# A change to a kernel

A Trainium2 kernel in raw Bass. Each change is traced through the code before it is run; then its result is given, and at the end why.

## The inputs

From the reference program:

~~~python
D_MODEL = 1024
BATCH = 1
SEQ = 2048
DEPTH = 1
CHUNK = 64
ROPE_THETA = 10000.0
EPS = 1e-6
NEG_INF = -1e30
ATT_HEAD_DIM = 64
ATT_WIDTH = D_MODEL // 2
ATT_HEADS = ATT_WIDTH // ATT_HEAD_DIM
ATT_KV_HEADS = ATT_HEADS // 4
ATT_GROUP = ATT_HEADS // ATT_KV_HEADS
KV_WIDTH = ATT_KV_HEADS * ATT_HEAD_DIM
WINDOW = 128
WINDOW_CHUNKS = WINDOW // CHUNK
WIN_KEYS = WINDOW_CHUNKS * CHUNK
HGRN_WIDTH = D_MODEL - ATT_WIDTH
HGRN_EXPAND = 128
HGRN_HEADS = HGRN_WIDTH // HGRN_EXPAND
HGRN_HEAD_K = HGRN_EXPAND
HGRN_HEAD_V = HGRN_WIDTH // HGRN_HEADS
D_MIX = ATT_WIDTH + HGRN_WIDTH
_IN_SIZES = (ATT_WIDTH, KV_WIDTH, KV_WIDTH, ATT_WIDTH,
             HGRN_WIDTH, HGRN_WIDTH, HGRN_WIDTH, HGRN_WIDTH)
P_IN = int(sum(_IN_SIZES))
SPLIT_POINTS = tuple(int(v) for v in np.cumsum(_IN_SIZES)[:-1])
kernel_name = "hybrid_swa_sink_hgrn2_block"
_drawn_inputs = setup_inputs
def setup_inputs(seed: int = 0) -> dict:
    key = jax.random.key(seed)
    ks = jax.random.split(key, 8)
    x = jax.random.normal(ks[0], (BATCH, SEQ, D_MODEL), jnp.float32)
    w_norm_pre = 1.0 + 0.01 * jax.random.normal(ks[1], (DEPTH, D_MODEL), jnp.float32)
    w_in = jax.random.normal(ks[2], (DEPTH, D_MODEL, P_IN), jnp.float32) * D_MODEL ** -0.5
    attn_sinks = 0.5 * jax.random.normal(ks[3], (DEPTH, ATT_HEADS), jnp.float32)
    hgrn_lb = 0.1 * jax.random.normal(ks[4], (DEPTH + 1, HGRN_WIDTH), jnp.float32)
    hgrn_norm = 1.0 + 0.01 * jax.random.normal(ks[5], (DEPTH, HGRN_HEAD_V), jnp.float32)
    w_out = jax.random.normal(ks[6], (DEPTH, D_MIX, D_MODEL), jnp.float32) * D_MIX ** -0.5
    w_norm_post = 1.0 + 0.01 * jax.random.normal(ks[7], (DEPTH, D_MODEL), jnp.float32)
    return {"x": x, "w_norm_pre": w_norm_pre, "w_in": w_in, "attn_sinks": attn_sinks,
            "hgrn_lb": hgrn_lb, "hgrn_norm": hgrn_norm, "w_out": w_out,
            "w_norm_post": w_norm_post}
def setup_inputs(seed=0):
    import zlib
    import numpy as np
    out = dict(_drawn_inputs(seed))
    spreads = {}
    factors = {'w_norm_pre': 3.397, 'attn_sinks': 64.0, 'hgrn_norm': 37.797, 'w_norm_post': 46.243}
    for name, (base, spread) in spreads.items():
        noise = np.random.default_rng([zlib.crc32(name.encode()), seed]).standard_normal(out[name].shape)
        drawn = base * np.exp(spread * noise) if base else spread * noise
        out[name] = __import__('jax').numpy.asarray(drawn.astype(out[name].dtype))
    for name, factor in factors.items():
        out[name] = (out[name] * factor).astype(out[name].dtype)
    return out
~~~

## The kernel

This version passes the check below. Parts that the changes do not touch are left out, as marked.

~~~python
import math
from contextlib import ExitStack
import numpy as np
import concourse.bass as bass
from concourse import mybir
FP32 = mybir.dt.float32
FP32R = mybir.dt.float32r
INT32 = mybir.dt.int32
ALU = mybir.AluOpType
ACT = mybir.ActivationFunctionType
AX = mybir.AxisListType
P = 128
SEQ, D_MODEL = 2048, 1024
N = 512
TILES = SEQ // N
KT = D_MODEL // P
CHUNK = 64
CHUNKS = N // CHUNK
PAIRS = N // P
HEADS = 4
QT = 4
# ... lines 22 to 25 left out
K_TILE, V_TILE = 0, 1
Q0, Z0 = 2, 2 + QT
H0 = Z0 + QT
OUT0 = H0 + 4 * HEADS
WT = OUT0 + KT
ROPE_TILES = [K_TILE] + [Q0 + j for j in range(QT)]
RAW_SLOTS = 4
SPLIT_SLOT = [s for r in (4, 4, 4, 4, 4, 4, 4, 3, 3) for s in range(r)]
SPLIT_SLOT = SPLIT_SLOT * (TILES - 1) + [w % 4 for w in range(WT)]
assert len(SPLIT_SLOT) == TILES * WT and OUT0 == 26
SCORES0 = Z0 + 3
PAIR0 = H0 + 3
XSQ = [s for s in range(PAIR0 + 3, OUT0) if (s - 1 - H0) % 4 != 0][:KT]
# ... lines 39 to 42 left out
def forget(h):
    return H0 + 4 * h
def query(h):
    return H0 + 4 * h + 1
def value(h):
    return H0 + 4 * h + 2
def gate(h):
    return H0 + 4 * h + 3
def before(i):
    return next((j for j in range(i - 1, -1, -1) if SPLIT_SLOT[j] == SPLIT_SLOT[i]), None)
# ... lines 53 to 61 stand in the diff
Y_POOL = (0, 2)
class Count:
    def __init__(self, sem, per_tile):
        self.sem, self.per_tile = sem, per_tile
    def start(self, engine):
        engine.sem_inc(self.sem, self.per_tile)
    def after(self, tile, i):
        assert -self.per_tile <= i < self.per_tile
        return tile * self.per_tile + (self.per_tile + i + 1)
def hybrid_block(nc, x, x_rows, weights, cos, sin, vectors, w_post, squares, out, kept):
    ctx = ExitStack()
    with ctx:
        def sb(name, shape, dt=FP32):
            return ctx.enter_context(nc.sbuf_tensor(name, [P] + shape, dt))
        def sem(name):
            return ctx.enter_context(nc.semaphore(name))
        x_in = sb("x_in", [KT, N])
        h_hi, h_lo = sb("h_hi", [KT, N], FP32R), sb("h_lo", [KT, N], FP32R)
        mix_hi, mix_lo = sb("mix_hi", [KT, N], FP32R), sb("mix_lo", [KT, N], FP32R)
        w_raw = sb("w_raw", [RAW_SLOTS, KT, P])
        w_hi, w_lo = (sb(n, [max(SPLIT_SLOT) + 1, KT, P], FP32R) for n in ("w_hi", "w_lo"))
        q_gate = sb("q_gate", [2 * QT, N])
        queries = q_gate[:, 0:QT, :].rearrange("p q n -> p (q n)").rearrange(
            "p (h c j n) -> p h c j n", h=2, c=CHUNKS, j=2)
        k_t = sb("k_t", [2, CHUNK + N])
        v_t = sb("v_t", [CHUNK + N])
        cos_t, sin_t = sb("cos_t", [N]), sb("sin_t", [N])
        f_a, f_b, f_c, f_d = (sb(f"f_{c}", [N]) for c in "abcd")
        g_a, g_b = sb("g_a", [N]), sb("g_b", [N])
        q_mid, k_mid = sb("q_mid", [N]), sb("k_mid", [N])
        v_r, z_r, h_mix = sb("v_r", [N]), sb("z_r", [N]), sb("h_mix", [N])
        probs = sb("probs", [2, 4, P])
        probs_t = sb("probs_t", [N])
        v_tok = sb("v_tok", [P])
        kv_tok = sb("kv_tok", [2, N])
        a_t = sb("a_t", [N])
        carry = sb("carry", [HEADS, P])
        read_state = sb("read_state", [PAIRS, P])
        x_sq, x_acc, x_scale = sb("x_sq", [N]), sb("x_acc", [N]), sb("x_scale", [N])
        reset = sb("reset", [N])
# ... lines 102 to 106 left out
        w_post_t = sb("w_post_t", [2, N])
# ... lines 108 to 125 left out
        bank = [ctx.enter_context(nc.psum_tensor(f"bank{i}", [P, N], FP32)) for i in range(8)]
        score_b, probs_b, att_b, tok_b, pair_b = bank[3:]
        def acc(w):
            return bank[w % 3]
        y_bank = (score_b, bank[2], bank[0], bank[1]), (probs_b, att_b, tok_b, pair_b)
        x_quarter = [sem(f"x_quarter{k}") for k in range(0, KT, 2)]
        tables_loaded, x_head = sem("tables_loaded"), sem("x_head")
# ... lines 133 to 139 stand in the diff
            return Count(sem(name), per_tile)
        tile_done = count("tile_done", WT - 2)
        x_summed, y_done = count("x_summed", 1), count("y_done", 8)
# ... lines 143 to 149 stand in the diff
        k_ready, v_ready, o_squared, o_rstd = (count(n, HEADS) for n in ("k_ready", "v_ready", "o_squared", "o_rstd"))
        mixa_hi, mixh_hi = count("mixa_hi", QT), count("mixh_hi", HEADS)
        x_squared, h_hi_done = count("x_squared", KT), count("h_hi_done", KT)
        y_squared, x_rstd, y_rstd = count("y_squared", 8), count("x_rstd", 1), count("y_rstd", 4)
        act_step = count("act_step", 2 * (QT + HEADS) + 2 * HEADS + HEADS + 1 + 4)
        tile_read = count("tile_read", OUT0)
        roped = count("roped", len(ROPE_TILES))
        gate_arg = count("gate_arg", QT + HEADS)
        f_gate, f_scan = count("f_gate", HEADS), count("f_scan", HEADS)
        a_masked, state_done, o_gated, head_mixed = (count(n, HEADS) for n in ("a_masked", "state_done", "o_gated", "head_mixed"))
        m_sub, p_inv, gated = (count(n, CHUNKS) for n in ("m_sub", "p_inv", "gated"))
        h_lo_done = count("h_lo_done", KT)
        gate_done = count("gate_done", QT + HEADS)
        f_arg, f_d_scaled = count("f_arg", HEADS), count("f_d_scaled", HEADS)
        y_read, y_biased, finished = count("y_read", 8), count("y_biased", 1), count("finished", 8 - len(Y_POOL))
        dve_step = count("dve_step", 1 + len(ROPE_TILES) + CHUNKS * 4 + HEADS * 8)
        dve_setup, lb_step = sem("dve_setup"), sem("lb_step")
        act_setup, sum_step, vec_loaded = sem("act_setup"), sem("sum_step"), sem("vec_loaded")
        lo_split = count("lo_split", WT)
        k_mid_done, o_low = count("k_mid_done", HEADS), count("o_low", HEADS)
        p_normed = count("p_normed", CHUNKS)
        mixa_lo, mixh_lo = count("mixa_lo", QT), count("mixh_lo", HEADS)
        x_added = count("x_added", KT - 1)
        y_scaled, finished_pool = count("y_scaled", 2), count("finished_pool", 2)
        pool_setup = sem("pool_setup")
        def loaded(sems, uses, tile, i, n=1):
            return (sems, tile * (16 * n * uses) + 16 * n * (i + 1))
        def wait_raw(engine, i):
            engine.wait_ge(w_loaded[i % RAW_SLOTS], 16 * (i // RAW_SLOTS + 1))
        def uses(slot, start, end):
            return SPLIT_SLOT[start:end].count(slot)
        def wait_saved(engine, i):
            slot = SPLIT_SLOT[i]
            engine.wait_ge(w_saved[slot], 32 * uses(slot, LATE, min(i, FRESH)))
        def wait_slot(engine, i):
# ... lines 185 to 189 left out
            else:
                engine.wait_ge(tile_done.sem, tile_done.after(tile, v - (v > OUT0 + 3)))
        def wait_split(engine, tile, w):
            slot, i = SPLIT_SLOT[tile * WT + w], tile * WT + w
            if i < FRESH:
                engine.wait_ge(lo_split.sem, lo_split.after(tile, w))
            else:
                engine.wait_ge(w_ready[slot], 32 * uses(slot, FRESH, i + 1))
# ... lines 198 to 205 left out
        def _(sp):
            def load_x(tile, k):
                if k == 0:
                    sp.wait_ge(h_lo_done.sem, h_lo_done.after(tile - 1, -1))
                    sp.wait_ge(x_squared.sem, x_squared.after(tile - 1, -1))
                    sp.wait_ge(finished.sem, finished.after(tile - 2, -1))
                    sp.wait_ge(finished_pool.sem, finished_pool.after(tile - 2, -1))
                sp.dma_start(x_in[:, k:k + 2, :],
                             x[bass.ts(tile, P), k * N:(k + 2) * N].rearrange("p (k n) -> p k n", n=N)).then_inc(x_quarter[k // 2], 16)
            def load_raw(i):
                if i >= RAW_SLOTS:
                    sp.wait_ge(lo_split.sem, lo_split.after(0, 0) + i - RAW_SLOTS)
# ... lines 218 to 220 left out
            def save_split(i):
                w, slot = i % WT, SPLIT_SLOT[i]
                sp.wait_ge(lo_split.sem, lo_split.after(0, 0) + i)
# ... lines 224 to 226 left out
            def load_split(tile, w):
                slot = SPLIT_SLOT[tile * WT + w]
                wait_slot(sp, tile * WT + w)
                wait_saved(sp, tile * WT + w)
# ... lines 231 to 233 left out
            def load_tables(t):
                sp.wait_ge(roped.sem, roped.after(t - 1, -1))
                sp.dma_start(cos_t[:, :], cos[bass.ts(t, P), :]).then_inc(tables_loaded, 16)
                sp.dma_start(sin_t[:, :], sin[bass.ts(t, P), :]).then_inc(tables_loaded, 16)
            def load_residual(t, half):
                k = half * KT // 2
                if t + 1 < TILES:
                    sp.wait_ge(h_lo_done.sem, h_lo_done.after(t + 1, k + KT // 2 - 1))
                else:
                    sp.wait_ge(h_lo_done.sem, h_lo_done.after(t, -1))
                    sp.wait_ge(x_squared.sem, x_squared.after(t, -1))
                    sp.wait_ge(finished.sem, finished.after(t - 1, -1))
                    sp.wait_ge(finished_pool.sem, finished_pool.after(t - 1, -1))
                sp.dma_start(x_in[:, k:k + KT // 2, :].rearrange("p (b h) n -> p b (h n)", h=2),
                             x_rows[bass.ds(t * N + half * 2 * P, 2 * P), :].rearrange("(b p) f -> p b f", p=P)).then_inc(res_loaded, 16)
            sp.dma_start(vec[:, :], vectors).then_inc(vec_loaded, 16)
            sp.dma_start(x_in[:, 0, :], x[0:P, 0:N]).then_inc(x_head, 16)
            load_raw(0)
            sp.dma_start(x_in[:, 1, :], x[0:P, N:2 * N]).then_inc(x_quarter[0], 16)
            for k in range(2, KT, 2):
                if k == 4:
                    load_raw(1)
                sp.dma_start(x_in[:, k:k + 2, :], x[0:P, k * N:(k + 2) * N].rearrange("p (k n) -> p k n", n=N)).then_inc(x_quarter[k // 2], 16)
            for t in range(TILES):
                for w in range(WT):
                    i = t * WT + w
                    if FIRST_SPLIT <= i < FRESH:
                        load_raw(i)
                    if LATE + RAW_SLOTS <= i < FRESH + RAW_SLOTS:
                        save_split(i - RAW_SLOTS)
                    if i >= FRESH:
                        load_split(t, w)
                    if t == 0 and w == RAW_SLOTS:
                        load_tables(0)
                    if w - H0 in range(0, KT, 2) and t + 1 < TILES:
                        load_x(t + 1, w - H0)
                    if w == OUT0 and t + 1 < TILES:
                        load_tables(t + 1)
                    if w == WT - 3:
# ... lines 273 to 278 stand in the diff
        def _(pe):
            for c in (tile_done, x_summed, y_done, scored, turned, weighed, k_turned, v_turned, a_done, u_done, o_done, o_summed):
                c.start(pe)
            def sum_x(tile):
                pe.wait_ge(y_read.sem, y_read.after(tile, -4))
                pe.wait_ge(x_added.sem, x_added.after(tile, KT - 2))
                pe.matmul(probs_b[:, :], ones, x_acc[:, :], start=True, stop=True).then_inc(x_summed.sem, 1)
            def products(t, w, m, last):
                k, part = m // 3, m % 3
                s = SPLIT_SLOT[t * WT + w]
                stationary, moving = ((w_hi, h_hi), (w_lo, h_hi), (w_hi, h_lo))[part]
                mm = pe.matmul(acc(w)[:, :], stationary[:, s, k, :], moving[:, k, :],
                               start=(m == 0), stop=(m == 3 * KT - 1), skip_group_check=True)
                if last:
                    mm.then_inc(tile_done.sem, 1)
            def out_product(t, half, k, b, part):
                w = OUT0 + 4 * half + k // 2
                mix, weight = ((mix_hi, w_hi), (mix_lo, w_hi), (mix_hi, w_lo))[part]
                mm = pe.matmul(y_bank[half][b][:, :], mix[:, k, b * P:(b + 1) * P],
                               weight[:, SPLIT_SLOT[t * WT + w], (k % 2) * 4:(k % 2) * 4 + 4, :].rearrange("p a m -> p (a m)"),
# ... lines 299 to 302 left out
            def scores(t, c):
                if c == 0:
                    pe.wait_ge(roped.sem, roped.after(t, QT))
# ... lines 306 to 320 left out
            def weigh(t, c):
                pe.wait_ge(p_turned.sem, p_turned.after(t, c))
# ... lines 323 to 326 left out
            def head_turn(t, h):
                pe.wait_ge(k_mid_done.sem, k_mid_done.after(t, h))
# ... lines 329 to 332 left out
                pe.wait_ge(tile_read.sem, tile_read.after(t, value(h)))
# ... lines 334 to 337 left out
            def head_products(t, h):
                pe.wait_ge(v_ready.sem, v_ready.after(t, h))
# ... lines 340 to 342 left out
                pe.wait_ge(k_ready.sem, k_ready.after(t, h))
# ... lines 344 to 360 left out
            def between(t, w, m):
                c = w - SCORES0
                if w == XSUM and m == (0 if t else 8):
                    pe.wait_ge(stored[1], 32)
# ... lines 365 to 384 left out
            for t in range(TILES):
                if t == 0:
                    for w, k, part in ENTRY:
                        if k == 0 and part == 0:
                            pe.wait_ge(y_read.sem, y_read.after(0, (2, 3)[w] - 8))
                            pe.wait_ge(hi_split.sem, hi_split.after(0, w))
# ... lines 391 to 397 left out
                for w in range(0 if t else V_TILE + 1, OUT0):
# ... lines 399 to 401 left out
                    else:
                        pe.wait_ge(tile_read.sem, tile_read.after(t, w - 3))
# ... lines 404 to 411 left out
                for i, (k, b) in enumerate(order):
                    for part in range(3):
# ... lines 414 to 416 left out
                        if part == 0 and k == 0 and b:
                            pe.wait_ge(tile_read.sem, tile_read.after(t, OUT0 - 4 + b))
# ... lines 419 to 421 left out
                    if i % 8 == 7:
                        mm.then_inc(tile_done.sem, 1)
# ... lines 424 to 427 left out
                if t + 1 < TILES:
                    for w in range(4):
# ... lines 430 to 434 left out
                        if w < 3:
                            mm.then_inc(tile_done.sem, 1)
                else:
                    for b, k in LAST:
                        if b == 0 and k % 2 == 0:
                            wait_split(pe, t, OUT0 + 4 + k // 2)
                        for part in range(3):
# ... lines 442 to 448 stand in the diff
            for i in range(2):
                act.dma_start(sq_in[:, i, :], squares[:, i * P:(i + 1) * P]).then_inc(stored[1], 16)
            links = [0]
            def then(tile, instruction):
# ... lines 453 to 455 left out
            def split_hi(i):
                wait_slot(act, i)
                wait_saved(act, i)
                wait_raw(act, i)
                act.activation(w_hi[:, SPLIT_SLOT[i], :, :], w_raw[:, i % RAW_SLOTS, :, :], ACT.Copy).then_inc(hi_split.sem, 1)
            def log1p_exp(tile, src, dst):
                then(tile, act.activation(dst, src, ACT.Abs))
                then(tile, act.activation(dst, dst, ACT.Exp, scale=-1.0))
                return act.activation(dst, dst, ACT.Ln, bias=1.0)
            def gate_first(t, i):
                act.wait_ge(tile_read.sem, tile_read.after(t, Z0 + i if i < QT else gate(i - QT)))
                act.wait_ge(gate_done.sem, gate_done.after(t, i - 1))
                log1p_exp(t, g_b[:, :], g_a[:, :]).then_inc(gate_ln.sem, 1)
            def gate_second(t, i):
                act.wait_ge(gate_arg.sem, gate_arg.after(t, i))
                act.activation(g_a[:, :], g_a[:, :], ACT.Exp).then_inc(gate_sig.sem, 1)
            def exp_scores(t, c):
                act.wait_ge(m_sub.sem, m_sub.after(t, c))
                act.activation(sink_d[:, :], sink_d[:, :], ACT.Exp, scale=SCALE)
                act.activation(probs[:, c % 2, :, :], probs[:, c % 2, :, :], ACT.Exp, scale=SCALE).then_inc(p_exp.sem, 1)
            def rstd(tile, src, dst, width, bias=eps[:, :]):
                then(tile, act.activation(dst, src, ACT.Ln, scale=1.0 / width, bias=bias))
                return act.activation(dst, dst, ACT.Exp, scale=-0.5)
            def square_x(tile, k):
# ... lines 480 to 482 left out
                dst = x_acc if k == 0 else x_sq
                act.activation(dst[:, :], x_in[:, k, :], ACT.Square).then_inc(x_squared.sem, 1)
            def round_h(tile, k):
                act.activation(h_hi[:, k, :], x_in[:, k, :], ACT.Copy, scale=w_pre[:, k:k + 1]).then_inc(h_hi_done.sem, 1)
            def square_y(t, half, b):
# ... lines 488 to 490 left out
                act.activation(f_c[:, :], y_bank[half][b][:, :], ACT.Square, accum_out=y_sq[:, i:i + 1]).then_inc(y_squared.sem, 1)
# ... lines 492 to 494 left out
            split_hi(0)
            for k in range(1, KT):
                act.wait_ge(x_quarter[k // 2], 16)
                round_h(0, k)
                if k == 3:
                    split_hi(1)
            split_hi(2)
            for k in range(KT):
                act.activation(q_gate[:, k, :], x_in[:, k, :], ACT.Square).then_inc(x_squared.sem, 1)
            for h in range(2):
                act.dma_start(w_post_t[:, h, :], w_post[:, h * N:(h + 1) * N]).then_inc(stored[0], 16)
            act.wait_ge(dve_setup, 2)
            act.activation(lb_e[:, :], lb_e[:, :], ACT.Exp).then_inc(act_setup, 1)
            for t in range(TILES):
                links[0] = 0
                for s in range(WT):
                    c = s - SCORES0
                    h, kind = divmod(s - 1 - H0, 4) if H0 < s <= OUT0 else (0, None)
                    z = s - 1 - Z0 if 0 <= s - 1 - Z0 < QT else None
                    if s == XSUM:
                        act.wait_ge(x_summed.sem, x_summed.after(t, 0))
                        rstd(t, probs_b[:, :], x_scale[:, :], D_MODEL).then_inc(x_rstd.sem, 1)
# ... lines 517 to 531 stand in the diff
                        act.wait_ge(tile_read.sem, tile_read.after(t, forget(h)))
                        log1p_exp(t, f_b[:, :], f_a[:, :]).then_inc(f_ln.sem, 1)
                    if kind == 1:
                        act.wait_ge(f_scan.sem, f_scan.after(t, h))
                        act.activation(f_b[:, :], f_c[:, :], ACT.Exp, scale=-1.0)
                        act.activation(to_mid[:, h % 2, :], g_mid[:, :], ACT.Exp)
                        act.activation(to_end[:, h % 2, :], by_pair(f_c[:, :])[:, :, P - 1], ACT.Exp)
                        act.activation(f_d[:, :], f_c[:, :], ACT.Exp).then_inc(f_exp.sem, 1)
                    if kind == 3:
                        gate_first(t, QT + h)
                    if 1 <= c <= CHUNKS:
                        act.wait_ge(turned.sem, turned.after(t, c - 1))
                        act.activation(v_tok[:, :], att_b[:, 2 * P:3 * P], ACT.Copy)
                        act.activation(probs_t[:, :], probs_b[:, :], ACT.Copy).then_inc(p_turned.sem, 1)
# ... lines 546 to 549 left out
                    if kind == 0:
                        act.wait_ge(f_arg.sem, f_arg.after(t, h))
                        act.activation(f_a[:, :], f_a[:, :], ACT.Exp).then_inc(f_sig.sem, 1)
                    if kind == 3:
                        gate_second(t, QT + h)
                    for head in range(HEADS):
# ... lines 556 to 563 stand in the diff
                        act.wait_ge(f_gate.sem, f_gate.after(t, h))
                        act.activation(f_b[:, :], f_b[:, :], ACT.Ln).then_inc(f_log.sem, 1)
                    for head in range(HEADS):
                        if s == gate(head):
                            act.wait_ge(k_turned.sem, k_turned.after(t, head))
                            act.activation(kv_tok[:, 0, :], tok_b[:, :], ACT.Copy).then_inc(k_ready.sem, 1)
                            act.wait_ge(v_turned.sem, v_turned.after(t, head))
                            act.activation(kv_tok[:, 1, :], pair_b[:, :], ACT.Copy).then_inc(v_ready.sem, 1)
# ... lines 572 to 578 left out
                    for j in MIXA.get(s, ()):
                        act.wait_ge(gated.sem, gated.after(t, CHUNKS - 1))
                        act.activation(mix_hi[:, j, :], q_gate[:, QT + j, :], ACT.Copy).then_inc(mixa_hi.sem, 1)
                    if s in XSQ and t + 1 < TILES:
                        square_x(t + 1, XSQ.index(s))
                    if s == OUT0 + 4:
                        for b in range(4):
                            square_y(t, 0, b)
                for b in range(4):
                    square_y(t, 1, b)
                    if b == 0:
# ... lines 590 to 602 stand in the diff
            for c in (tile_read, roped, gate_arg, f_gate, f_scan, a_masked, state_done, o_gated,
                      head_mixed, m_sub, p_inv, gated, gate_done, f_arg, f_d_scaled, h_lo_done, y_read, y_biased, finished, dve_step):
                c.start(dve)
            links = [0]
            def then(tile, instruction):
                instruction.then_inc(dve_step.sem, 1)
                dve.wait_ge(dve_step.sem, dve_step.after(tile, links[0]))
                links[0] += 1
            def low_h(tile, k):
# ... lines 612 to 617 stand in the diff
            dve.memset(eps[:, :], EPS)
            dve.wait_ge(vec_loaded, 16)
            for k in range(KT):
                low_h(0, k)
                if k in (0, 3, KT - 1):
                    i = (0, 3, KT - 1).index(k)
                    dve.wait_ge(hi_split.sem, hi_split.after(0, i))
                    dve.tensor_tensor(w_lo[:, i, :, :], w_raw[:, i, :, :], w_hi[:, i, :, :], ALU.subtract).then_inc(lo_split.sem, 1)
            dve.tensor_tensor(lb_m[:, :], lb_in[:, 0:HEADS], lb_in[:, HEADS:], ALU.max).then_inc(lb_step, 1)
            dve.wait_ge(lb_step, 1)
            dve.tensor_tensor(lb_e[:, 0:HEADS], lb_in[:, 0:HEADS], lb_m[:, :], ALU.subtract)
            dve.tensor_tensor(lb_e[:, HEADS:], lb_in[:, HEADS:], lb_m[:, :], ALU.subtract).then_inc(dve_setup, 1)
            for k in range(1, KT):
# ... lines 631 to 633 left out
                dve.tensor_tensor(x_acc[:, :], x_acc[:, :] if k > 1 else q_gate[:, 0, :], q_gate[:, k, :],
# ... lines 635 to 640 left out
            dve.tensor_tensor(lb[:, :], lb_e[:, 0:HEADS], lb_m[:, :], ALU.mult).then_inc(lb_step, 1)
            dve.wait_ge(lb_step, 4)
            dve.tensor_scalar(lb_rest[:, :], lb[:, :], -1.0, 1.0, ALU.mult, ALU.add)
            dve.tensor_scalar(sink8[:, :], sink_in, 1.0 / SCALE, None, ALU.mult)
            dve.wait_ge(stored[1], 32)
# ... lines 646 to 666 stand in the diff
                        rows = slice(64 * g, 64 * g + 64)
                        last = dve.tensor_tensor(k_t[rows, g, CHUNK:], a[rows, :], b[rows, :], ALU.add)
                else:
                    dve.wait_ge(stored[0], t * 32 + 32)
                    last = dve.tensor_tensor(queries[:, (r - 1) // 2, :, (r - 1) % 2, :], per_chunk(a[:, :]),
                                             per_chunk(b[:, :]), ALU.add)
                last.then_inc(roped.sem, 1)
            def gate_scale(t, w, i):
                dve.wait_ge(tile_done.sem, tile_done.after(t, w))
                dve.wait_ge(gate_done.sem, gate_done.after(t, i - 1))
                dve.tensor_tensor(g_b[:, :], acc(w)[:, :], x_scale[:, :], ALU.mult).then_inc(tile_read.sem, 1)
            def gate_first(t, i):
                dve.wait_ge(gate_ln.sem, gate_ln.after(t, i))
                dve.scalar_tensor_tensor(g_a[:, :], g_b[:, :], 0.0, g_a[:, :], ALU.min, ALU.subtract).then_inc(gate_arg.sem, 1)
            def gate_second(t, i, dst):
                dve.wait_ge(gate_sig.sem, gate_sig.after(t, i))
                if i < QT:
                    dve.tensor_tensor(dst, g_b[:, :], g_a[:, :], ALU.mult).then_inc(gate_done.sem, 1)
                else:
                    dve.scalar_tensor_tensor(dst, g_b[:, :], w_head, g_a[:, :], ALU.mult, ALU.mult).then_inc(gate_done.sem, 1)
            def mask_head(t, h):
                dve.wait_ge(a_done.sem, a_done.after(t, h))
                dve.tensor_scalar(read_state[:, 0, :], carry[:, h, :], to_mid[:, h % 2, 0:1], None, ALU.mult)
                dve.copy_predicated(by_pair(a_t[:, :]), causal.unsqueeze(1).broadcast_to([P, PAIRS, P]),
                                    by_pair(pair_b[:, :])).then_inc(a_masked.sem, 1)
            def carry_head(t, h):
# ... lines 693 to 695 left out
                then(t, dve.scalar_tensor_tensor(pair_state[:, 0, :], carry[:, h, :], start, tok_b[:, pair(0)], ALU.mult, ALU.add))
                for p in range(1, PAIRS):
                    step = to_next[:, p - 1:p]
                    follows = dve.scalar_tensor_tensor(pair_state[:, p, :], pair_state[:, p - 1, :], step, tok_b[:, pair(p)],
                                                       ALU.mult, ALU.add)
                    last = dve.tensor_scalar(read_state[:, p, :], pair_state[:, p - 1, :], step, None, ALU.mult)
# ... lines 702 to 704 left out
                dve.tensor_scalar(carry[:, h, :], pair_state[:, PAIRS - 1, :], to_end[:, h % 2, PAIRS - 1:], None, ALU.mult)
            def gate_head(t, h):
                dve.wait_ge(gate_done.sem, gate_done.after(t, QT + h))
                dve.wait_ge(o_squared.sem, o_squared.after(t, h))
                dve.tensor_tensor(h_mix[:, :], pair_b[:, :], z_r[:, :], ALU.mult).then_inc(o_gated.sem, 1)
            def mix_head(t, h):
                dve.wait_ge(o_rstd.sem, o_rstd.after(t, h))
                dve.wait_ge(o_gated.sem, o_gated.after(t, h))
                dve.tensor_tensor(h_mix[:, :], h_mix[:, :], o_scale[:, :], ALU.mult).then_inc(head_mixed.sem, 1)
            def softmax_first(t, c):
                pr = probs[:, c % 2, :, :]
                src = score_b[:, :].rearrange("p (b m) -> p b m", b=4)
                dve.wait_ge(scored.sem, scored.after(t, c))
                if t == 0 and c == 0:
                    pr, src = pr[:, :, CHUNK:], src[:, :, CHUNK:]
                then(t, dve.reduce_max(top[:, :], src, axis=AX.X))
                then(t, dve.tensor_tensor(s_max[:, :], top[:, :], sink8[:, :], ALU.max))
                dve.tensor_tensor(sink_d[:, :], sink8[:, :], s_max[:, :], ALU.subtract)
                dve.tensor_tensor(pr, src, s_max[:, :].unsqueeze(2).broadcast_to(list(pr.shape)), ALU.subtract).then_inc(m_sub.sem, 1)
            def softmax_sums(t, c):
                dve.wait_ge(p_exp.sem, p_exp.after(t, c))
# ... lines 726 to 729 left out
            def copy_y(t, half, b):
                dve.wait_ge(y_squared.sem, y_squared.after(t, 4 * half + b))
                dve.tensor_tensor(q_gate[:, 2 * b + half, :], y_bank[half][b][:, :], w_post_t[:, half, :], ALU.mult).then_inc(y_read.sem, 1)
            for t in range(TILES):
                links[0] = 0
# ... lines 735 to 740 stand in the diff
                        gate_scale(t, gate(h_of), QT + h_of)
                    if kind == 0:
                        dve.wait_ge(tile_done.sem, tile_done.after(t, forget(h_of)))
# ... lines 744 to 754 stand in the diff
                            gate_head(t, h)
                        if s == gate(h) + 4:
                            mix_head(t, h)
                            if h == HEADS - 1:
                                dve.wait_ge(mixh_hi.sem, mixh_hi.after(t, h))
                                dve.tensor_tensor(mix_lo[:, KT - 1, :], h_mix[:, :], mix_hi[:, KT - 1, :], ALU.subtract).then_inc(mixh_lo.sem, 1)
                    if kind == 2:
                        dve.wait_ge(tile_done.sem, tile_done.after(t, query(h_of)))
                        dve.wait_ge(o_done.sem, o_done.after(t, h_of - 1))
                        dve.wait_ge(f_d_scaled.sem, f_d_scaled.after(t, h_of))
                        dve.tensor_tensor(q_mid[:, :], acc(query(h_of))[:, :], f_d[:, :], ALU.mult).then_inc(tile_read.sem, 1)
                        dve.wait_ge(head_mixed.sem, head_mixed.after(t, h_of - 1))
                        dve.wait_ge(tile_done.sem, tile_done.after(t, value(h_of)))
                        dve.tensor_tensor(v_r[:, :], acc(value(h_of))[:, :], x_scale[:, :], ALU.mult).then_inc(tile_read.sem, 1)
# ... lines 769 to 776 stand in the diff
                        gate_first(t, s - 1 - Z0)
                    if kind == 0:
                        dve.wait_ge(f_ln.sem, f_ln.after(t, h_of))
                        dve.scalar_tensor_tensor(f_a[:, :], f_b[:, :], 0.0, f_a[:, :], ALU.min, ALU.subtract).then_inc(f_arg.sem, 1)
                    if kind == 1:
                        dve.wait_ge(f_exp.sem, f_exp.after(t, h_of))
                        dve.tensor_tensor(f_d[:, :], f_d[:, :], x_scale[:, :], ALU.mult).then_inc(f_d_scaled.sem, 1)
# ... lines 784 to 789 left out
                    if 0 <= s - 1 - Z0 < QT:
                        dve.wait_ge(stored[1], t * 48 + 32)
                        gate_second(t, s - 1 - Z0, q_gate[:, s - 1 - Z0 + QT, :])
                    if kind == 0:
                        dve.wait_ge(f_sig.sem, f_sig.after(t, h_of))
                        then(t, dve.tensor_scalar(f_b[:, :], f_a[:, :], lb_rest[:, h_of:h_of + 1], lb[:, h_of:h_of + 1],
                                                  ALU.mult, ALU.add))
                        dve.tensor_scalar(f_a[:, :], f_b[:, :], -1.0, 1.0, ALU.mult, ALU.add).then_inc(f_gate.sem, 1)
# ... lines 798 to 801 left out
                    if 1 <= c <= CHUNKS:
                        gates = q_gate[:, QT:, chunk(c - 1)]
# ... lines 804 to 806 left out
                        dve.tensor_tensor(gates, att_b[:, 0:2 * P].rearrange("p (j n) -> p j n", j=QT), gates,
                                          ALU.mult).then_inc(gated.sem, 1)
                        if c == CHUNKS:
                            dve.tensor_copy(k_t[:, :, 0:CHUNK], k_t[:, :, N:])
                            dve.tensor_copy(v_t[:, 0:CHUNK], v_t[:, N:])
                    if kind == 0:
                        dve.wait_ge(f_log.sem, f_log.after(t, h_of))
                        then(t, dve.tensor_tensor_scan(f_c[:, :], reset[:, :], f_b[:, :], 0.0, ALU.mult, ALU.add))
# ... lines 815 to 820 stand in the diff
                        dve.tensor_scalar(y_bias[:, :], y_sq[:, 0:4], 1.0 / D_MODEL, EPS, ALU.mult, ALU.add).then_inc(y_biased.sem, 1)
                for b in range(4):
                    copy_y(t, 1, b)
                    if b == 0:
# ... lines 825 to 827 left out
                    for half in range(b in Y_POOL, 2):
                        y = q_gate[:, 2 * b + half, :]
                        dve.scalar_tensor_tensor(y, y, y_scale[:, b:b + 1], x_in[:, 2 * b + half, :], ALU.mult, ALU.add).then_inc(finished.sem, 1)
            assert links[0] == dve_step.per_tile, links[0]
        @block.gpsimd
        def _(pool):
            for c in (lo_split, k_mid_done, o_low, p_normed, mixa_lo, mixh_lo, x_added,
                      y_scaled, finished_pool):
# ... lines 836 to 841 stand in the diff
                pr = probs[:, c % 2, :, :]
                pool.wait_ge(p_inv.sem, p_inv.after(t, c))
                pool.tensor_tensor(pr, pr, s_inv[:, :].unsqueeze(2).broadcast_to([P, 4, P]), ALU.mult).then_inc(p_normed.sem, 1)
            def add_x(tile, k):
# ... lines 846 to 853 left out
            pool.wait_ge(lo_split.sem, lo_split.after(0, 2))
            for t in range(TILES):
                for s in range(WT):
                    c = s - SCORES0
                    h_of, kind = divmod(s - 1 - H0, 4) if H0 < s <= OUT0 else (0, None)
                    if s - 1 in XSQ[1:] and t + 1 < TILES:
                        add_x(t + 1, XSQ.index(s - 1))
                    for j in MIXA.get(s - 1, ()):
                        pool.wait_ge(mixa_hi.sem, mixa_hi.after(t, j))
                        pool.tensor_tensor(mix_lo[:, j, :], q_gate[:, QT + j, :], mix_hi[:, j, :], ALU.subtract).then_inc(mixa_lo.sem, 1)
                    for h in range(HEADS):
                        if s == gate(h) + 3:
                            pool.wait_ge(o_squared.sem, o_squared.after(t, h))
                            pool.tensor_tensor(o_sq_lo, o_sq[:, :], o_sq_hi, ALU.subtract).then_inc(o_low.sem, 1)
                        if s == gate(h) + 5 and h < HEADS - 1:
                            pool.wait_ge(mixh_hi.sem, mixh_hi.after(t, h))
                            pool.tensor_tensor(mix_lo[:, QT + h, :], h_mix[:, :], mix_hi[:, QT + h, :],
# ... lines 871 to 878 stand in the diff
                        pool.wait_ge(f_exp.sem, f_exp.after(t, h_of))
                        pool.wait_ge(a_done.sem, a_done.after(t, h_of - 1))
                        pool.tensor_tensor(k_mid[:, :], f_a[:, :], f_b[:, :], ALU.mult).then_inc(k_mid_done.sem, 1)
                pool.wait_ge(y_read.sem, y_read.after(t, 3))
                pool.wait_ge(res_loaded, t * 32 + 32)
                for b in Y_POOL:
                    y = q_gate[:, 2 * b, :]
                    pool.wait_ge(y_rstd.sem, y_rstd.after(t, b))
                    pool.tensor_tensor(y, y, y_scale[:, b:b + 1].broadcast_to([P, N]), ALU.mult).then_inc(y_scaled.sem, 1)
                    pool.wait_ge(y_scaled.sem, y_scaled.after(t, b // 2))
                    pool.tensor_tensor(y, y, x_in[:, 2 * b, :], ALU.add).then_inc(finished_pool.sem, 1)
def weight_tiles(w_in, w_out):
# ... lines 891 to 900 left out
    rows = np.concatenate(rows, axis=0).reshape(4, 2, P, 2, N).transpose(3, 0, 2, 1, 4)
    return np.concatenate([columns.reshape(OUT0 * P, KT * P), rows.reshape(KT * P, KT * P)], axis=0)
def rope_tables():
# ... lines 904 to 908 left out
    tiled = lambda a: np.ascontiguousarray(a.reshape(P, TILES, N).transpose(1, 0, 2).reshape(TILES * P, N), dtype=np.float32)
    return tiled(cos), tiled(sin)
def kernel(x, w_norm_pre, w_in, attn_sinks, hgrn_lb, hgrn_norm, w_out, w_norm_post):
# ... lines 912 to 914 left out
    by_tile = x[0].reshape(TILES, N, KT, P).transpose(0, 3, 2, 1).reshape(TILES * P, KT * N)
# ... lines 916 to 935 left out
~~~

## The check

Each version is built for the chip and then run in the instruction-level simulator with its race detector on. The run must end, and the outputs must be finite and agree with the reference within bounds. A version can fail by a data race, a semaphore race, a deadlock, NaN or inf, wrong values, a read of memory that it has not written, or a refusal by the build. The simulator fills memory that was never written with NaN and refuses most reads of bytes that still belong to an earlier tile. The race detector takes semaphore waits and drains, with what follows from them, as order. Queue order serves between TensorE's matmuls and transposes, except in the row-tile case below; on another engine it does not order a compute instruction's write after an earlier compute instruction's read, whatever the distance. It also counts as data races, when nothing orders them, two engines on one PSUM bank and 32-partition quadrant, reads included; two matmuls from different row tiles of one tiling mode into one bank and quadrant; and two Pool instructions in which different Q7 cores both read or both write the same 16 partitions, the cores being counted from each operand's start partition. A wait on an engine's compute instruction covers its earlier compute instructions. Most reads of SBUF or PSUM bytes last written under another tensor's name are refused, padding included.

## Change 1, to the kernel above

~~~diff
--- before.py
+++ after.py
@@ -53,9 +53,10 @@
 def split_at(s):
     return [w for w in (s + 2, s + 3) if w - s == (2 if w % WT in (0, 1, 2, 31, 32, 33) else 3)]
 def splits(t, s):
-    return [w for w in split_at(s) if 2 < t * WT + w < FRESH]
+    return [t * WT + w for w in split_at(s) if 2 < t * WT + w < FRESH]
 LATE = 6
 FRESH = WT + LATE
+DVE_LOW = range(H0 + 8, WT)
 FIRST_SPLIT = 2
 ENTRY = [(w, k - lag, part) for first, last in ((0, 4), (4, 6), (6, 8)) for w in (K_TILE, V_TILE)
          for k in range(first, last + 1) for lag, part in ((0, 0), (1, 1), (1, 2)) if first <= k - lag < last]
@@ -133,7 +134,6 @@
         w_loaded = [sem(f"w_loaded{i}") for i in range(RAW_SLOTS)]
         w_saved = [sem(f"w_saved{i}") for i in range(max(SPLIT_SLOT) + 1)]
         w_ready = [sem(f"w_ready{i}") for i in range(max(SPLIT_SLOT) + 1)]
-        swapped = [sem(f"swapped{i}") for i in range(2)]
         res_loaded = sem("res_loaded")
         stored = [sem(f"stored{i}") for i in range(2)]
         def count(name, per_tile):
@@ -143,7 +143,7 @@
         scored, turned, weighed = (count(n, CHUNKS) for n in ("scored", "turned", "weighed"))
         k_turned, v_turned, a_done, u_done = (count(n, HEADS) for n in ("k_turned", "v_turned", "a_done", "u_done"))
         o_done, o_summed = count("o_done", HEADS), count("o_summed", HEADS)
-        hi_split = count("hi_split", WT)
+        hi_split, swapped = count("hi_split", WT), count("swapped", len(ROPE_TILES))
         gate_ln, gate_sig = (count(n, QT + HEADS) for n in ("gate_ln", "gate_sig"))
         f_ln, f_sig, f_log, f_exp = (count(n, HEADS) for n in ("f_ln", "f_sig", "f_log", "f_exp"))
         p_exp, p_turned = count("p_exp", CHUNKS), count("p_turned", CHUNKS)
@@ -273,6 +273,13 @@
                         load_residual(t, 0)
                     if w == WT - 1:
                         load_residual(t, 1)
+                for b, cols in ((0, (0, 1)), (1, (0, 1)), (2, (0, 1)), (3, (0,)), (3, (1,))):
+                    pieces = sum(2 - (i in Y_POOL) for i in range(b)) + cols[-1] + 1 - (b in Y_POOL)
+                    sp.wait_ge(finished.sem, finished.after(t, pieces - 1))
+                    if b in Y_POOL:
+                        sp.wait_ge(finished_pool.sem, finished_pool.after(t, b // 2))
+                    sp.dma_start(out[bass.ds(t * N + b * P, P), cols[0] * N:(cols[-1] + 1) * N].rearrange("p (h n) -> p h n", n=N),
+                                  q_gate[:, 2 * b + cols[0]:2 * b + cols[-1] + 1, :]).then_inc(stored[b // 2], 16)
             sp.wait_ge(stored[0], 32 * (TILES + 1))
             sp.wait_ge(stored[1], 48 * TILES + 32)
         @block.tensor
@@ -442,7 +449,7 @@
                             out_product(t, 1, k, b, part)
         @block.scalar
         def _(act):
-            for c in (hi_split, gate_ln, gate_sig, f_ln, f_sig, f_log, f_exp, p_exp, p_turned, k_ready, v_ready,
+            for c in (hi_split, swapped, gate_ln, gate_sig, f_ln, f_sig, f_log, f_exp, p_exp, p_turned, k_ready, v_ready,
                       o_squared, o_rstd, mixa_hi, mixh_hi, x_squared, h_hi_done, y_squared, x_rstd, y_rstd, act_step):
                 c.start(act)
             act.preload_act_table_set("natural_log_exp_and_others")
@@ -517,15 +524,17 @@
                     for k in H_PARTS.get(s, ()) if t + 1 < TILES else ():
                         round_h(t + 1, k)
                     if s == K_TILE + 1:
-                        for w in splits(t, s):
-                            split_hi(t * WT + w)
+                        for i in splits(t, s):
+                            split_hi(i)
                     if s - 1 in ROPE_TILES:
                         r = ROPE_TILES.index(s - 1)
-                        src, dst = ((f_a, f_b), (f_c, f_d))[r % 2]
-                        act.wait_ge(tile_read.sem, tile_read.after(t, s - 1))
+                        dst = (f_b, f_d)[r % 2]
+                        act.wait_ge(tile_done.sem, tile_done.after(t, s - 1))
+                        act.wait_ge(roped.sem, roped.after(t, r - 2))
+                        act.wait_ge(k_mid_done.sem, k_mid_done.after(t, -1))
                         for b in range(4):
-                            act.dma_start(dst[32 * b:32 * b + 32, :],
-                                          src[32 * (b ^ 1):32 * (b ^ 1) + 32, :]).then_inc(swapped[r % 2], 16)
+                            copy = act.activation(dst[32 * b:32 * b + 32, :], acc(s - 1)[32 * (b ^ 1):32 * (b ^ 1) + 32, :], ACT.Copy)
+                        copy.then_inc(swapped.sem, 1)
                     if z is not None:
                         gate_first(t, z)
                     if kind == 0:
@@ -556,8 +565,8 @@
                         if s == gate(head) + 4:
                             act.wait_ge(head_mixed.sem, head_mixed.after(t, head))
                             act.activation(mix_hi[:, QT + head, :], h_mix[:, :], ACT.Copy).then_inc(mixh_hi.sem, 1)
-                    for w in splits(t, s) if s != K_TILE + 1 else ():
-                        split_hi(t * WT + w)
+                    for i in splits(t, s) if s != K_TILE + 1 else ():
+                        split_hi(i)
                     if 3 <= c < CHUNKS:
                         exp_scores(t, c)
                     if kind == 0:
@@ -590,13 +599,14 @@
                         act.wait_ge(y_biased.sem, y_biased.after(t, 0))
                     act.wait_ge(y_squared.sem, y_squared.after(t, 4 + b))
                     rstd(t, y_sq[:, 4 + b:5 + b], y_scale[:, b:b + 1], D_MODEL, y_bias[:, b:b + 1]).then_inc(y_rstd.sem, 1)
-                for b, cols in ((0, (0, 1)), (1, (0, 1)), (2, (0, 1)), (3, (0,)), (3, (1,))):
-                    pieces = sum(2 - (i in Y_POOL) for i in range(b)) + cols[-1] + 1 - (b in Y_POOL)
-                    act.wait_ge(finished.sem, finished.after(t, pieces - 1))
-                    if b in Y_POOL:
-                        act.wait_ge(finished_pool.sem, finished_pool.after(t, b // 2))
-                    act.dma_start(out[bass.ds(t * N + b * P, P), cols[0] * N:(cols[-1] + 1) * N].rearrange("p (h n) -> p h n", n=N),
-                                  q_gate[:, 2 * b + cols[0]:2 * b + cols[-1] + 1, :]).then_inc(stored[b // 2], 16)
+                if t + 1 < TILES:
+                    for b, cols in ((0, (0, 1)), (1, (0, 1)), (2, (0, 1)), (3, (0,)), (3, (1,))):
+                        pieces = sum(2 - (i in Y_POOL) for i in range(b)) + cols[-1] + 1 - (b in Y_POOL)
+                        act.wait_ge(finished.sem, finished.after(t, pieces - 1))
+                        if b in Y_POOL:
+                            act.wait_ge(finished_pool.sem, finished_pool.after(t, b // 2))
+                        act.dma_start(out[bass.ds(t * N + b * P, P), cols[0] * N:(cols[-1] + 1) * N].rearrange("p (h n) -> p h n", n=N),
+                                      q_gate[:, 2 * b + cols[0]:2 * b + cols[-1] + 1, :]).then_inc(stored[b // 2], 16)
             assert links[0] == act_step.per_tile, links[0]
         @block.vector
         def _(dve):
@@ -612,6 +622,12 @@
                 dve.wait_ge(h_hi_done.sem, h_hi_done.after(tile, k))
                 dve.scalar_tensor_tensor(h_lo[:, k, :], x_in[:, k, :], w_pre[:, k:k + 1], h_hi[:, k, :],
                                          ALU.mult, ALU.subtract).then_inc(h_lo_done.sem, 1)
+            def split_lo(i):
+                dve.wait_ge(hi_split.sem, hi_split.after(0, 0) + i)
+                if i in (DVE_LOW.start, DVE_LOW.stop):
+                    dve.wait_ge(lo_split.sem, lo_split.after(0, 0) + i - 1)
+                s = SPLIT_SLOT[i]
+                dve.tensor_tensor(w_lo[:, s, :, :], w_raw[:, i % RAW_SLOTS, :, :], w_hi[:, s, :, :], ALU.subtract).then_inc(lo_split.sem, 1)
             dve.memset(ones, 1.0).then_inc(dve_setup, 1)
             dve.memset(by_pair(reset[:, :])[:, :, 1:P], 1.0)
             dve.memset(by_pair(reset[:, :])[:, :, 0:1], 0.0)
@@ -646,21 +662,16 @@
             dve.wait_ge(pool_setup, 1)
             def per_chunk(ap):
                 return ap.rearrange("p (c n) -> p c n", n=CHUNK)
-            def rope_copy(t, r):
-                w = ROPE_TILES[r]
-                src = (f_a, f_c)[r % 2]
-                dve.wait_ge(tile_done.sem, tile_done.after(t, w))
-                dve.wait_ge(k_mid_done.sem, k_mid_done.after(t, -1))
-                dve.wait_ge(roped.sem, roped.after(t, r - 2))
-                dve.tensor_copy(src[:, :], acc(w)[:, :]).then_inc(tile_read.sem, 1)
             def rope_turn(t, r):
                 a, b = ((f_a, f_b), (f_c, f_d))[r % 2]
                 if r == 0:
                     dve.wait_ge(tables_loaded, t * 32 + 32)
+                    dve.wait_ge(x_rstd.sem, x_rstd.after(t, 0))
                     dve.tensor_tensor(cos_t[:, :], cos_t[:, :], x_scale[:, :], ALU.mult)
                     then(t, dve.tensor_tensor(sin_t[:, :], sin_t[:, :], x_scale[:, :], ALU.mult))
-                dve.wait_ge(*loaded(swapped[r % 2], (3, 2)[r % 2], t, r // 2, 4))
-                dve.tensor_tensor(a[:, :], a[:, :], cos_t[:, :], ALU.mult)
+                dve.wait_ge(swapped.sem, swapped.after(t, r))
+                dve.wait_ge(k_mid_done.sem, k_mid_done.after(t, -1))
+                dve.tensor_tensor(a[:, :], acc(ROPE_TILES[r])[:, :], cos_t[:, :], ALU.mult).then_inc(tile_read.sem, 1)
                 then(t, dve.tensor_tensor(b[:, :], b[:, :], sin_t[:, :], ALU.mult))
                 if r == 0:
                     for g in range(2):
@@ -735,6 +746,8 @@
                 for s in range(WT):
                     c = s - SCORES0
                     h_of, kind = divmod(s - 1 - H0, 4) if H0 < s <= OUT0 else (0, None)
+                    if s - 2 in ROPE_TILES:
+                        rope_turn(t, ROPE_TILES.index(s - 2))
                     if 0 <= s - 1 - Z0 < QT:
                         gate_scale(t, s - 1, s - 1 - Z0)
                     if kind == 3:
@@ -744,11 +757,8 @@
                         dve.wait_ge(k_mid_done.sem, k_mid_done.after(t, h_of - 1))
                         dve.wait_ge(roped.sem, roped.after(t, QT))
                         dve.tensor_tensor(f_b[:, :], acc(forget(h_of))[:, :], x_scale[:, :], ALU.mult).then_inc(tile_read.sem, 1)
-                    if s - 1 in ROPE_TILES:
-                        rope_copy(t, ROPE_TILES.index(s - 1))
                     if s - 1 == V_TILE:
                         dve.wait_ge(tile_done.sem, tile_done.after(t, V_TILE))
-                        dve.wait_ge(x_rstd.sem, x_rstd.after(t, 0))
                         dve.tensor_tensor(v_t[:, CHUNK:], acc(V_TILE)[:, :], x_scale[:, :], ALU.mult).then_inc(tile_read.sem, 1)
                     for h in range(HEADS):
                         if s == gate(h) + 3:
@@ -769,8 +779,6 @@
                         then(t, dve.tensor_tensor(to_next[:, :], to_end[:, h_of % 2, 0:PAIRS - 1], to_mid[:, h_of % 2, 1:], ALU.mult))
                     for k in H_PARTS.get(s, ()) if t + 1 < TILES else ():
                         low_h(t + 1, k)
-                    if s - 2 in ROPE_TILES:
-                        rope_turn(t, ROPE_TILES.index(s - 2))
                     if 0 <= c < CHUNKS:
                         softmax_first(t, c)
                     if 0 <= s - 1 - Z0 < QT:
@@ -815,6 +823,9 @@
                         then(t, dve.tensor_copy(g_mid[:, :], by_pair(f_c[:, :])[:, :, CHUNK - 1]))
                         dve.tensor_tensor(by_pair(f_c[:, :]), by_pair(f_c[:, :]), g_mid[:, :].unsqueeze(2).broadcast_to([P, PAIRS, P]),
                                           ALU.subtract).then_inc(f_scan.sem, 1)
+                    for i in splits(t, s):
+                        if i in DVE_LOW:
+                            split_lo(i)
                     if s == OUT0 + 4:
                         for b in range(4):
                             copy_y(t, 0, b)
@@ -836,6 +847,8 @@
                 c.start(pool)
             def split_lo(i):
                 pool.wait_ge(hi_split.sem, hi_split.after(0, 0) + i)
+                if i in (DVE_LOW.start, DVE_LOW.stop):
+                    pool.wait_ge(lo_split.sem, lo_split.after(0, 0) + i - 1)
                 s = SPLIT_SLOT[i]
                 pool.tensor_tensor(w_lo[:, s, :, :], w_raw[:, i % RAW_SLOTS, :, :], w_hi[:, s, :, :], ALU.subtract).then_inc(lo_split.sem, 1)
             def norm_probs(t, c):
@@ -871,8 +884,9 @@
                                                ALU.subtract).then_inc(mixh_lo.sem, 1)
                     if 0 <= c < 3:
                         norm_probs(t, c)
-                    for w in splits(t, s):
-                        split_lo(t * WT + w)
+                    for i in splits(t, s):
+                        if i not in DVE_LOW:
+                            split_lo(i)
                     if 3 <= c < CHUNKS:
                         norm_probs(t, c)
                     if kind == 1:
~~~

### Trace

1. The diff, hunk by hunk.
- Hunk 1: `splits` returns absolute indices `i`, and `DVE_LOW = range(H0 + 8, WT)` is new.
- Hunks 2 and 3: the DMA semaphores `swapped[0..1]` become one Count of 5 per tile.
- Hunk 4 (sync): five output DMAs from `q_gate` to `out` are added with increments of `stored`, after waits on `finished` and `finished_pool`.
- Hunk 5: ACT starts `swapped`.
- Hunks 6 and 7: ACT uses the absolute indices. It swaps 32-row blocks by four copies from `acc(s - 1)` into `f_b`/`f_d`.
- Hunk 8: ACT's output DMAs are guarded by `t + 1 < TILES`.
- Hunk 9: DVE gains `split_lo`.
- Hunk 10: `rope_copy` is removed, and `rope_turn` reads PSUM.
- Hunks 11 to 13: `rope_turn` moves to the start of the step, and V's `x_rstd` wait goes.
- Hunk 14: DVE performs the splits in `DVE_LOW`.
- Hunks 15 and 16: Pool's `split_lo` gets handover waits, and Pool skips `DVE_LOW`.

2. Constants. Z0 = 6, H0 = 10, OUT0 = 26, WT = 34, LATE = 6, FRESH = 40. `DVE_LOW` is 18..33. TILES = 4.

3. Handover of `lo_split`. Pool does 3..17, DVE 18..33, Pool 34..39. At i = 18 DVE waits `after(0,0) + 17`, which is 18 completed splits, so 0..17 are done. At i = 34 Pool waits for 0..33. The waits at i = 18 on Pool and i = 34 on DVE are never reached. The low splits 0..2 are on DVE, and Pool waits for `after(0, 2)` before its loop. Increments therefore never overlap between the engines. `w_raw` reuse waits on the same count. This closes.

4. Is `tile_read` still incremented in tile order? K (w=0) is read by `rope_turn` at s=2, ahead of V (w=1) later in s=2. Q tiles 2..5 are read at s=4..7. At s=7 `rope_turn` comes before `gate_scale` of w=6. The order 0,1,2,...,6 holds.

5. Does the removed DVE wait on `roped(r - 2)` leave a write-after-read on `f_a`/`f_c`? `rope_turn(2)` writes `f_a`, which the add of r=0 read. DVE waits `swapped.after(t, 2)`. ACT issued that copy after `act.wait_ge(roped.sem, roped.after(t, r - 2))`, so the order follows through ACT. The Pool read of `f_a` is covered by the kept `k_mid_done` wait. ACT's write of `f_d` at t>0 comes after its own `finished` waits of the previous tile, which cover DVE's `q_mid` read. Closed.

6. PSUM. ACT reads `acc(s - 1)` after `tile_done`. DVE reads that bank only after `swapped`. PE reuses it after `tile_read`, which follows both. The operands are fp32 PSUM reads of 32 partitions into SBUF, and the Trainium skill lists ScalarE as a reader of PSUM. Count: one `swapped` increment per r, 5 per tile. Closed.

7. `x_rstd` now gates `tile_read(t, 0)`, so PE tile 3 depends on `sum_x`. That is safe for XSUM = 2 and a cycle for XSUM = 3. The line that defines XSUM is left out, so no finding rests on it.

8. Output DMAs on the sync queue. The added `for b, cols` stands at 16 columns, the level of `for w in range(WT):`, so it runs inside `for t in range(TILES)` for every t and not only the last. ACT still issues its own for t = 0, 1, 2. Each of those blocks would be written twice to `out`, from two queues, with `stored` incremented twice as often. No line orders the two writers. `dve.wait_ge(stored[0], t * 32 + 32)` would then be met by a mixture of increments. Does the run get that far?

9. What does sync have to do after the tile 0 outputs? In the w loop, `if FIRST_SPLIT <= i < FRESH: load_raw(i)` uses i = t*34 + w. Raw tiles 0 and 1 are loaded up front, and 2..33 during t=0. Tiles 34..39 are loaded at t=1, w=0..5, now behind the tile 0 output block. The first wait of that block: b=0, cols=(0,1), pieces = 0 + 1 + 1 - 1 = 1, so `sp.wait_ge(finished.sem, finished.after(0, 0))` = 6 + 1 = 7. The start gives 6, so one DVE `finished` increment from tile 0 is needed.

10. Who needs raw 34? ACT at t=0, s=32: `split_at(32)` tests w=34 (34 % 34 = 0 is in the set, and the difference is 2, kept) and w=35 (remainder 1 needs difference 2 and has 3, dropped). `splits(0, 32)` = [34], since 2 < 34 < 40. ACT runs `split_hi(34)`, whose `wait_raw` is `engine.wait_ge(w_loaded[34 % 4], 16 * (34 // 4 + 1))`, i.e. `w_loaded[2] >= 144`. Slot 2 receives i = 2, 6, ..., 30 during tile 0, eight loads or 128. The ninth is i = 34. ACT stops at 128.

11. Could `finished` of tile 0 arrive regardless? DVE issues it after `copy_y(t, 1, 0)`, which waits `y_squared.after(0, 4)`. Its increment comes from ACT's `square_y(t, 1, 0)`, in the loop `for b in range(4)` after the whole s loop, hence after s=32. At s=30 ACT issues only the four squares of half 0, so `y_squared` lacks the fifth.

12. The cycle is: sync waits for `finished` 7; DVE waits for `y_squared` of half 1; ACT waits for `w_loaded[2]` 144; the load of raw 34 is behind sync's wait. No other engine loads raw tiles. Before the change the outputs were on ACT, after its s loop, so sync passed on to t=1 and loaded 34 without waiting for `finished(0)`. `load_x` for tile 1 waits on `finished` only for `finished.after(-1, -1)`, which is 0 and always met, so it does not hide this.

13. Could the double output of step 8 be reported earlier? ACT's copy of the DMAs is after its s loop, and sync's first is behind `finished` 7. Neither issues one output DMA. The write race and the mixed `stored` increments are later faults. The cycle is independent of timing.

14. Ranking: the tile 0 cycle through `sp.wait_ge(finished.sem, ...)`, `wait_raw` for i=34 and `square_y(t, 1, 0)` is certain on every schedule and met first. The duplicated writes to `out` and `stored` come after it. The forecast is a hang in tile 0.

Verdict before the run: it deadlocks (chance of passing: 3 in 100).

### Result

The version deadlocked.

~~~text
DeadlockException: Deadlock detected!
simulate(): machine quiescent with 42 timeline(s) still parked — deadlock:
  core 0 I-1908: parked on SemWait { wait: SyncWait { sync_type: semaphore, id: 180, ant_name: Some("lo_split"), wait_mode: sem_ge_imm, wait_value: Some(68), wait_reg: None }, receive_overhead_ns: 29 }
  core 0 I-1925: parked on Device
~~~

## Trying a fix

The message shows two of 42 parked timelines. `lo_split` 68 is `after(0, 0) + 33`: start 34 plus splits 0..33. In tile 0 the printed wait that fits is `wait_split` of w = 33, likely PE's, so split 33 is missing. Step 8 found the misplaced block and step 9 where sync stops, but ACT stops one step before step 10's place. At s = 31 `split_hi(33)` calls `wait_saved`: slot 2 was used by 6, 10, ..., 30, so `w_saved[2]` must reach 7 * 32 = 224. `save_split(30)` is issued at i = 34, behind the added outputs, leaving 192. Those outputs need `finished` 7, which needs ACT's squares of half 1. Sync must issue only the last tile's outputs, after its tile loop, matching ACT's guard `t + 1 < TILES`. A dedent supplies that, with t left at 3, and removes the double output.

~~~diff
--- before.py
+++ after.py
@@ -274,11 +274,11 @@
                     if w == WT - 1:
                         load_residual(t, 1)
-                for b, cols in ((0, (0, 1)), (1, (0, 1)), (2, (0, 1)), (3, (0,)), (3, (1,))):
-                    pieces = sum(2 - (i in Y_POOL) for i in range(b)) + cols[-1] + 1 - (b in Y_POOL)
-                    sp.wait_ge(finished.sem, finished.after(t, pieces - 1))
-                    if b in Y_POOL:
-                        sp.wait_ge(finished_pool.sem, finished_pool.after(t, b // 2))
-                    sp.dma_start(out[bass.ds(t * N + b * P, P), cols[0] * N:(cols[-1] + 1) * N].rearrange("p (h n) -> p h n", n=N),
-                                  q_gate[:, 2 * b + cols[0]:2 * b + cols[-1] + 1, :]).then_inc(stored[b // 2], 16)
+            for b, cols in ((0, (0, 1)), (1, (0, 1)), (2, (0, 1)), (3, (0,)), (3, (1,))):
+                pieces = sum(2 - (i in Y_POOL) for i in range(b)) + cols[-1] + 1 - (b in Y_POOL)
+                sp.wait_ge(finished.sem, finished.after(t, pieces - 1))
+                if b in Y_POOL:
+                    sp.wait_ge(finished_pool.sem, finished_pool.after(t, b // 2))
+                sp.dma_start(out[bass.ds(t * N + b * P, P), cols[0] * N:(cols[-1] + 1) * N].rearrange("p (h n) -> p h n", n=N),
+                              q_gate[:, 2 * b + cols[0]:2 * b + cols[-1] + 1, :]).then_inc(stored[b // 2], 16)
             sp.wait_ge(stored[0], 32 * (TILES + 1))
             sp.wait_ge(stored[1], 48 * TILES + 32)
~~~

Sync reaches i = 34 in tile 0 without waiting for `finished`, so save 30 and raw 34 are issued. Each tile is stored once: ACT gives 32 and 48 for tiles 0 to 2, sync the same for tile 3, which matches the final waits of 160 and 224. The last increments follow DVE's waits on `stored`. The remaining risk is a fault hidden so far in later tiles: the PSUM swap or the handover back to Pool at i = 34. Chance of passing: 86 in 100.

The patched version passed the check.

The pass confirms that the placement of sync's outputs caused the deadlock, and the check reports no later fault; the patched version was not run on a chip. The patch cures the fault: sync now writes tile 3, ACT tiles 0 to 2, and nothing that the change set out to do is given up. A guard `if t + 1 == TILES:` inside the loop would serve too. "the printed wait that fits" overlooks Pool's handover at i = 34, also for 68, but behind its `hi_split` wait for 69. That PE is the parked engine stays likely, not shown.

## Why change 1 failed

A queue cannot pass its own wait, so everything that sync issues after a wait also waits. A wait for one tile's results must not stand ahead of a load or save that the engines need in order to produce them. Both follow from the code's in-order queues, so a chip would hang too (not run).

Before the change the outputs were on ACT, after its s loop, and sync went on to tile 1 unhindered.

The trace in hindsight. Steps 8 and 9 decided it: the block is inside the tile loop, and its first wait needs a `finished` increment of tile 0.

- Step 10, "ACT stops at 128", is false. ACT stops at s=31, before that wait. Step 9 listed the late raw loads but missed that the save of tile 30 is behind the block as well.
- Step 12, "DVE waits for `y_squared` of half 1", is false. DVE is at s=31, waiting for `hi_split` 35 + 33 = 68. Its link "ACT waits for `w_loaded[2]` 144" is false for the reason given under step 10.
- Step 14, which calls the cycle through `wait_raw` for i=34 "met first", is false: the cycle through the save is. Its forecast of a hang in tile 0 holds.

The trace's link would have let `lo_split` reach 68, so a timeline parked on that value excludes it. Step 7 left XSUM open; the pass shows no cycle there. The double output of step 8 is absent from the patched version.

To carry over. When waits for a tile's results move onto a queue that also issues loads and saves, list every load and save behind them and find the earliest consumer that the producing engines need before those results. Check also whether the moved block is inside or behind the tile loop.
